# Two-layer diffusion transformer block: pooling mixer, attention, modulated MLPs, final norm

A Trainium2 kernel in Tile, and a series of changes to it. Each change is traced through the code, then its result is given.

For the first layer, `ada0_products(b)` loads modulation weights by DMA, multiplies them with `s_w` on the PE and copies the result into a `row`; `ada0_done(b, row)` transposes that row and writes columns `4 * b` to `4 * b + 3` of `mod[0]`. Blocks 2 and 3 also yield `am[0][0]`, blocks 4 and 5 yield `gp`, blocks 8 and 9 yield `am[0][1]`, and blocks 6 and 7 are the shifts that the unit loop reads from columns 24 to 31. The mixer transposes the input, normalises it, multiplies it by band matrices in `pool_tile`, mixes it in `mix` and adds it to `h_lat` and `h_ctx` through `gp`; MLPs with high and low F32R parts, attention and a final norm follow. Dependencies between engines come from the order in which the code accesses each tile, and slots of one tag are given at first write. The PE follows the written order through the mixer, and DVE and Activation join it from the tail to `by_hand.close()`.

## The inputs

The reference program's inputs, by name, type and shape:

~~~text
x: float32 [1, 512, 1024]
c: float32 [1, 1024]
ctx: float32 [1, 256, 1024]
c_ctx: float32 [1024]
ada_w: float32 [2, 1024, 6144]
ada_b: float32 [2, 6144]
norm_g: float32 [2, 2, 1024]
mlp_w1: float32 [2, 1024, 4096]
mlp_w2: float32 [2, 4096, 1024]
pool_w: float32 [1, 4, 256, 256]
pool_scale: float32 [1, 1024]
attn_w_qkv: float32 [1, 1024, 2048]
attn_w_o: float32 [1, 1024, 1024]
attn_q_g: float32 [1, 128]
attn_k_g: float32 [1, 128]
gm_w_in: float32 [0, 1024, 4096]
gm_ln_g: float32 [0, 2048]
gm_ln_b: float32 [0, 2048]
gm_ws: float32 [0, 8, 128, 128]
gm_bs: float32 [0, 8, 128]
gm_w_out: float32 [0, 2048, 1024]
final_g: float32 [1024]
~~~

## The kernel

This version passes the check below. Parts that the changes do not touch are left out, as marked.

~~~python
import math
from contextlib import ExitStack
import concourse.bass as bass
import concourse.tile as tile
from concourse import mybir
from concourse._compat import with_exitstack
F32 = mybir.dt.float32
F32R = mybir.dt.float32r
AF = mybir.ActivationFunctionType
ALU = mybir.AluOpType
AX = mybir.AxisListType
P = 128
D = 1024
KT = D // P
SEQ = 512
CTX = 256
T = SEQ + CTX
FF = 4096
CH = 256
NCH = FF // CH
HD = 128
NH = 8
NKV = 4
EPS = 1e-6
WINDOWS = (2, 4, 8, 16)
PAD = 8
PADW = PAD + SEQ + PAD + CTX + PAD
LAT0 = PAD
CTX0 = PAD + SEQ + PAD
GRID_W = 64
PASSES = ((0, 0), (0, 1), (1, 0))
CG = 4
ADA_1 = (0, 2, 4, 5, 6, 1, 7, 3, 8, 9, 10, 11)
STRASSEN_FROM = (5, 4)
BEHIND = 600
@with_exitstack
def dit_block_kernel(ctx: ExitStack, tc: tile.TileContext, xT, cols, adab, adaw, w1, w2, wqkv, wo,
# ... lines 38 to 40 left out
    def sb(stack, name, bufs):
        return stack.enter_context(tc.tile_pool(name=name, bufs=bufs))
# ... lines 43 to 51 left out
    mm, aux = (ctx.enter_context(tc.tile_pool(name=n, bufs=b, space=bass.MemoryType.PSUM))
# ... lines 53 to 58 left out
    def new(p, shape, dt, tag, bufs=None):
        uid[0] += 1
        kw = {"bufs": bufs} if bufs else {}
        return p.tile(shape, dt, tag=tag, name=f"{tag}{uid[0]}", **kw)
    def ps_mm():
        return new(mm, [P, 1024], F32, "mm")
    def ps_aux():
        return new(aux, [P, 512], F32, "aux")
    def hilo(hi, lo, src, lo_eng=dve):
        act.activation(hi, src, AF.Copy)
        lo_eng.tensor_tensor(lo, src, hi.bitcast(F32), op=ALU.subtract)
    ident = const.tile([P, P], F32, tag="ident", name="ident")
    nc.sync.dma_start(ident, eye)
    pcol = const.tile([P, 8, KT], F32, tag="pcol", name="pcol")
    nc.sync.dma_start(pcol, cols)
    h_lat = big.tile([P, KT, SEQ], F32, tag="h_lat", name="h_lat")
    h_ctx = big.tile([P, KT, CTX], F32, tag="h_ctx", name="h_ctx")
    praw = (praws, [P, 1024], F32, "praw")
    ada_acc = ada_r = None
    edges = pp.tile([P, 4, 2, PAD], F32, tag="edges", name="edges")
# ... lines 79 to 82 left out
    bcol = pp.tile([P, 2, 48], F32, tag="bcol", name="bcol")
# ... lines 84 to 88 left out
    pw = pp.tile([P, KT, 256], F32, tag="pw", name="pw")
# ... lines 90 to 95 left out
    ones_r = const.tile([P, P], F32R, tag="ones", name="ones")
# ... lines 97 to 100 left out
    neghalf = const.tile([P, 8], F32, tag="neghalf", name="neghalf")
    pool.memset(neghalf, -0.5)
    mod = [const.tile([P, 48, 2], F32, tag=f"mod{i}", name=f"mod{i}") for i in range(2)]
    dve.tensor_copy(mod[1], bcol[:, 1].unsqueeze(2).to_broadcast([P, 48, 2]))
    am = [[const.tile([P, KT, 2], F32, tag=f"am{i}{j}", name=f"am{i}{j}") for j in range(2)] for i in range(2)]
    gp = const.tile([P, KT, 2], F32, tag="gp", name="gp")
    s_f = const.tile([P, KT, 2], F32, tag="s_f", name="s_f")
    cc = pcol[:, 6:8, :].rearrange("p s k -> p k s")
    th = new(sm, [P, KT, 2], F32, "sm16", 2)
    act.activation(th, cc, AF.Tanh, scale=0.5)
    th2 = new(sm, [P, KT, 2], F32, "sm16", 2)
    dve.scalar_tensor_tensor(th2, th, 1.0, cc, op0=ALU.add, op1=ALU.mult)
    dve.tensor_scalar(s_f, th2, 0.5, None, op0=ALU.mult)
    s_w = new(pp, [P, KT, P // CG], F32, "s_w")
    dve.memset(s_w, 0.0)
    dve.tensor_copy(s_w[:, :, :2], s_f)
    def load_w(src, lo_eng=dve, ring=None, raw=None):
        t = new(wp, [P, 2, 1024], F32R, "w")
        if raw is None:
            raw = new(*(ring or (raws, [P, 1024], F32, "raw")))
            nc.sync.dma_start(raw, src)
        hilo(t[:, 0], t[:, 1], raw, lo_eng)
        return t
    def a_scale(i, j, k0, k1):
        ns = 1 if i and j else 2
        g = pcol[:, 2 * i + j, k0:k1].unsqueeze(2).to_broadcast([P, k1 - k0, ns])
        s = (1 + 3 * j) * 8
        dve.scalar_tensor_tensor(am[i][j][:, k0:k1, :ns], mod[i][:, s + k0 : s + k1, :ns], 1.0, g, op0=ALU.add, op1=ALU.mult)
    def ada_done(i, b):
        k0 = 4 * (b % 2)
        if b // 2 in (1, 4):
            a_scale(i, b // 2 // 3, k0, k0 + 4)
        if i == 0 and b // 2 == 2:
            g = pcol[:, 4, k0 : k0 + 4].unsqueeze(2).to_broadcast([P, 4, 2])
            dve.tensor_tensor(gp[:, k0 : k0 + 4], mod[0][:, 16 + k0 : 20 + k0], g, op=ALU.mult)
    def ada0_block(b):
        ada0_done(b, ada0_products(b))
    def ada0_products(b):
        ps = ps_aux()
        for u in range(4):
            if (b, u) in ((5, 3), (9, 3)):
                t = new(raws, [P, 1024], F32, "raw")
                nc.sync.dma_start(t, adaw[0, b, u])
            elif b in landing:
                t = landing[b][:, u]
                nc.sync.dma_start(t, adaw[0, b, u])
            elif early:
                t = early.pop(0)
            else:
                t = new(*praw)
                nc.sync.dma_start(t, adaw[0, b, u])
            for kk in range(2):
                kt = 2 * u + kk
                o = kt % CG * (P // CG)
                pe.matmul(ps[o : o + P // CG, :512], s_w[:, kt], t[:, kk * 512 : kk * 512 + 512],
                          start=kt < CG, stop=kt >= KT - CG)
        row = new(sc, [P, 512], F32, "sc")
        act.activation(row, ps[:, :512], AF.Copy)
        return row
    def ada0_done(b, row):
        pt = ps_aux()
        for c in range(4):
            pe.transpose(pt[:, c * P : c * P + P], row[:, c * P : c * P + P], ident)
        tmp = new(sm, [P, 4, 2], F32, "sm8")
        sums = pt.rearrange("p (c j s) -> p c s j", c=4, j=CG)[:, :, :2]
        dve.tensor_reduce(tmp, sums, axis=AX.X, op=ALU.add)
        bias = bcol[:, 0, 4 * b : 4 * b + 4].unsqueeze(2).to_broadcast([P, 4, 2])
        dve.tensor_tensor(mod[0][:, 4 * b : 4 * b + 4], tmp, bias, op=ALU.add)
        ada_done(0, b)
    def ada1_block(b):
        streams = (0, 1) if b < 4 else (0,)
        acc = ada_acc
        for u in range(4):
            t = new(*praw)
            nc.sync.dma_start(t, adaw[1, b, u])
            for kk in range(2):
                w = t[:, kk * 512 : kk * 512 + 512]
                kt = 2 * u + kk
                for s in streams:
                    scal = s_f[:, kt, s : s + 1]
                    if kt == 0:
                        dve.tensor_scalar(acc[:, s], w, scal, None, op0=ALU.mult)
                    else:
                        dve.scalar_tensor_tensor(acc[:, s], w, scal, acc[:, s], op0=ALU.mult, op1=ALU.add)
        yield
        rows = []
        for s in streams:
            r = ada_r
            hilo(r[0], r[1], acc[:, s])
            ps = ps_aux()
            for x in range(2):
                pe.matmul(ps, ones_r, r[x], start=x == 0, stop=x == 1)
            row = new(sc, [1, 512], F32, "sc")
            act.activation(row, ps[:1], AF.Copy)
            rows.append(row)
        yield
        for s, row in zip(streams, rows):
            pt = ps_aux()
            for c in range(4):
                pe.transpose(pt[:, c : c + 1], row[:, c * P : c * P + P], ident[:1, :1])
            x = mod[1][:, 4 * b : 4 * b + 4, s]
            dve.tensor_tensor(x, pt[:, :4], x, op=ALU.add)
        ada_done(1, b)
    def hs(k0, k1, c0, n):
        if c0 < SEQ:
            return h_lat[:, k0:k1, c0 : c0 + n]
        return h_ctx[:, k0:k1, c0 - SEQ : c0 - SEQ + n]
    def new_m(name, ctx_too=True):
        parts = [[big.tile([P, KT, SEQ], F32R, tag=t, name=f"{name}_{t}") for t in ("m_hi", "m_lo")]]
        if ctx_too:
            parts.append([[mc.tile([P, 4, CTX], F32R, tag="mc", name=f"{name}_c{x}{i}") for i in range(2)] for x in range(2)])
        return parts
    def ms(m, x, k, c0, n):
        if c0 < SEQ:
            return m[0][x][:, k, c0 : c0 + n]
        k0, k = (k.start // 4, slice(k.start % 4, (k.stop - 1) % 4 + 1)) if isinstance(k, slice) else (k // 4, k % 4)
        return m[1][x][k0][:, k, c0 - SEQ : c0 - SEQ + n]
    def squares(acc, k, w, c0, n, place=None):
        if acc is None:
            acc = new(accp[0], [P, w, n], F32, accp[1]) if place is None else place
            act.activation(acc, hs(k, k + w, c0, n), AF.Square)
        else:
            sq = new(sc, [P, w, n], F32, "sc")
            act.activation(sq, hs(k, k + w, c0, n), AF.Square)
            dve.tensor_tensor(acc, acc, sq, op=ALU.add)
        return acc
    def all_squares(c0, n, place=None, k1=KT):
        acc, w = None, 512 // n if place is None else place.shape[1]
        for k in range(0, k1, w):
            acc = squares(acc, k, w, c0, n, place)
        return acc
    def rstd_cols(n, accs, ps):
        m = n // P
        sums = [acc[:, j] for acc in accs for j in range(acc.shape[1])]
        for i in range(m):
            for j, x in enumerate(sums):
                pe.matmul(ps[:, i : i + 1], x[:, i * P : i * P + P], ones[:, :1], start=j == 0, stop=j == len(sums) - 1)
        var = new(sm, [P, m], F32, "sm8")
        dve.tensor_scalar(var, ps[:, :m], 1.0 / D, EPS, op0=ALU.mult, op1=ALU.add)
        rr = new(sm, [P, m], F32, "sm8")
        pool.tensor_tensor(rr, var, neghalf[:, :m], op=ALU.pow)
        return rr
    def spread_rstd(n, accs, bank=None):
        ps, o = (ps_aux(), 256) if bank else (ps_mm(), 512)
        rr = rstd_cols(n, accs, ps)
        return spread(rr, n, ps[:, o : o + n])
    def spread(rr, n, ps):
        for i in range(n // P):
            pe.matmul(ps[:, i * P : i * P + P], rr[:, i : i + 1].to_broadcast([P, P]), ident, start=True, stop=True)
        return ps
    def rstd(c0, n, acc=None, place=None, bank=None):
        ps = spread_rstd(n, [all_squares(c0, n) if acc is None else acc], bank)
        rb = new(rbp[0], [P, n], F32, rbp[1]) if place is None else place
        act.activation(rb, ps, AF.Copy)
        return rb
    def modulated(i, j, ranges, m, both=True):
        for k in range(0, KT, 2):
            for c0, n, rb in ranges:
                s = 0 if c0 < SEQ else 1
                w = 512 // n
                for k0 in range(k, k + 2, w):
                    t = new(sc, [P, w, n], F32, "sc")
                    dve.tensor_tensor(t, hs(k0, k0 + w, c0, n), rb.unsqueeze(1).to_broadcast([P, w, n]), op=ALU.mult)
                    for x in range(w):
                        a, b = am[i][j][:, k0 + x, s : s + 1], mod[i][:, 24 * j + k0 + x, s : s + 1]
# ... lines 266 to 270 left out
            yield
    def norm_steps(i, j, c0, n, m, acc=None, place=None, bank=None):
        rb = rstd(c0, n, acc, place, bank)
        yield
        yield from modulated(i, j, [(c0, n, rb)], m)
    def step(steps):
        while steps:
            try:
                next(steps[0])
                return
            except StopIteration:
                steps.pop(0)
    def run(*steps):
        steps = list(steps)
        while steps:
            step(steps)
    def add_gated(dt, ps, gate, c0, n):
        s = 0 if c0 < SEQ else 1
        h = hs(dt, dt + 1, c0, n)[:, 0]
        dve.scalar_tensor_tensor(h, ps, gate[:, dt, s : s + 1], h, op0=ALU.mult, op1=ALU.add)
    def blocks_of(ranges):
        for c0, n in ranges:
            while n > 0:
                k = min(n, 512 - c0 % 512)
                yield c0, k
                c0, n = c0 + k, n - k
    def m1_chunk(ws, outs, m, groups):
# ... lines 298 to 302 left out
        for ranges in groups:
            for w, ps in zip(ws, pss):
                for k in range(KT):
                    for wx in range(2):
                        lhs = w[:, wx, k * P : k * P + P]
                        for ax in range(2 - wx):
                            for c0, cn in blocks_of(ranges):
                                pe.matmul(ps[:, c0 : c0 + cn], lhs, ms(m, ax, k, c0, cn),
                                          start=k + wx + ax == 0, stop=k == KT - 1 and wx == 1)
        m1_done(outs, pss)
    def m1_done(outs, pss):
        for a, ps in zip(outs, pss):
            n = ps.shape[1]
            r = new(rp, [P, T], F32, "r")[:, :n]
            act.activation(r, ps, AF.Relu)
            hi = a[:, 0, :n]
            act.activation(hi, r, AF.Square)
            act.activation(r, r, AF.Square)
            dve.tensor_tensor(a[:, 1, :n], r, hi.bitcast(F32), op=ALU.subtract)
    def strassen_inputs(m, xs, tmp, cuts):
        def quarter(i, j):
            return [m[0][x][:, 4 * i : 4 * i + 4, 256 * j : 256 * j + 256] for x in range(2)]
        def total(dst, a, b, op):
            s, e = (new(tmp[0], [P, 4, 256], F32, tmp[1]) for _ in range(2))
            with tc.high_priority(offset=-BEHIND):
                for o, x in ((s, 0), (e, 1)):
                    dve.tensor_tensor(o, a[x].bitcast(F32), b[x].bitcast(F32), op=op)
                dve.tensor_tensor(s, s, e, op=ALU.add)
                hilo(dst[0], dst[1], s)
        b11, b12, b21, b22 = (quarter(i, j) for i in range(2) for j in range(2))
        b7, b6, b1 = ([t[:, x] for x in range(2)] for t in xs)
        sums = ((b7, b21, b22, ALU.add), (b6, b11, b12, ALU.add), (b1, b11, b22, ALU.add),
                (b12, b12, b22, ALU.subtract), (b21, b21, b11, ALU.subtract))
        def steps(todo):
            for x in todo:
                total(*x)
                yield
        return (b22, b12, b21, b11, b7, b6, b1), [steps(sums[i:j]) for i, j in zip((0,) + cuts, cuts + (5,))]
    def m1_strassen(raw, inputs, a, op, m=None):
        op, eng = op(), pool if m else dve
        a11, a12, a21, a22 = (raw[:, i, 512 * j : 512 * j + 512] for i in range(2) for j in range(2))
        ps, px, py = ps_mm(), ps_aux(), ps_aux()
        places = [ps[:, i * 256 : i * 256 + 256] for i in range(4)] + [px[:, :256], px[:, 256:], py[:, :256]]
        parts = [(a11, a12, ALU.add, -1), (a11, None, None, 1), (a22, None, None, 1), (a21, a22, ALU.add, -1),
                 (a12, a22, ALU.subtract, 1), (a21, a11, ALU.subtract, 1), (a11, a22, ALU.add, 1)]
        if m:
            parts += [(a12, None, None, 1), (a21, None, None, 1)]
        got = []
        for n, (x, y, how, sign) in enumerate(parts):
            w = op(n)
            got.append(w)
            if y is not None:
                t = new(sc, [P, 512], F32, "sc")
                eng.tensor_tensor(t, x, y, op=how)
                x = t
            if sign > 0:
                hilo(w[:, 0], w[:, 1], x, eng if n == 6 else dve)
            else:
                act.activation(w[:, 0], x, AF.Copy, scale=-1.0)
                dve.scalar_tensor_tensor(w[:, 1], x, -1.0, w[:, 0].bitcast(F32), op0=ALU.mult, op1=ALU.subtract)
            if n < 7:
                for k in range(4):
                    for wx in range(2):
                        for ax in range(2 - wx):
                            pe.matmul(places[n], w[:, wx, k * P : k * P + P], inputs[n][ax][:, k],
                                      start=k + wx + ax == 0, stop=k == 3 and wx == 1)
        q = ps.rearrange("p (q n) -> p q n", q=4)
        t = new(sc, [P, 2, 256], F32, "sc")
        act.activation(t, q[:, 0::3], AF.Copy)
        c, d = (new(rp, [P, T], F32, "r")[:, :512].rearrange("p (q n) -> p q n", q=2) for _ in range(2))
        dve.tensor_tensor(c, q[:, 1:3], t, op=ALU.subtract)
        for i in range(2):
            dve.tensor_tensor(d[:, i], q[:, 2 - i], t[:, i], op=ALU.add)
        dve.tensor_tensor(d, d, px.rearrange("p (q n) -> p q n", q=2), op=ALU.add)
        dve.tensor_tensor(d, d, py[:, :256].unsqueeze(1).to_broadcast([P, 2, 256]), op=ALU.add)
        blocks = a.rearrange("p t x (b n) -> p (t x b) n", n=256)
        todo = [(c, c, 1, 5), (d, d, 0, 7)]
        if m:
            pc = ps_aux()
            for t, ws in enumerate(((got[1], got[7]), (got[8], got[2]))):
                for k in range(KT):
                    for wx in range(2):
                        for ax in range(2 - wx):
                            pe.matmul(pc[:, t * 256 : t * 256 + 256], ws[k // 4][:, wx, k % 4 * P : k % 4 * P + P],
                                      ms(m, ax, k, SEQ, CTX), start=k + wx + ax == 0, stop=k == KT - 1 and wx == 1)
            todo.append((new(sc, [P, 2, 256], F32, "sc"), pc.rearrange("p (q n) -> p q n", q=2), 2, 6))
        for r, src, o, stride in todo:
            hi, lo = (blocks[:, o + x : o + x + stride + 1 : stride] for x in (0, 3))
            act.activation(r, src, AF.Relu)
            act.activation(hi, r, AF.Square)
            act.activation(r, r, AF.Square)
            dve.tensor_tensor(lo, r, hi.bitcast(F32), op=ALU.subtract)
    beside = []
    def m2_chunk(ws, a, gate, ranges, side=None, start=(), at=6, each=None):
# ... lines 397 to 474 left out
    bands = pp.tile([P, 4, 3, P + 2 * PAD], F32, tag="bands", name="bands")
    steps = [pp.tile([P, P + 4 * PAD], F32, tag=f"step{i}", name=f"step{i}") for i in range(3)]
# ... lines 477 to 480 left out
    for g, win in enumerate(WINDOWS):
# ... lines 482 to 486 left out
        for e in range(3):
            todo = [(bands[:, g, e, 1:], cur[:, PAD + 1 : 3 * PAD + P], PAD + 1)]
            if e:
                o = PAD if e == 1 else P
                v = new(sm, [P, PAD], F32, "sm8")
                dve.tensor_tensor(v, cur[:, PAD + o : 2 * PAD + o], edges[:, g, e - 1], op=ALU.mult)
                todo.append((bands[:, g, e, o : o + PAD], v, PAD + o))
            for dst, src, o in todo:
                dve.scalar_tensor_tensor(dst, src, 1.0 / win, steps[0][:, o : o + dst.shape[1]], op0=ALU.mult, op1=ALU.subtract)
    segs = ((0, 0, SEQ), (1, SEQ, CTX))
    by_hand = ExitStack()
    by_hand.enter_context(tc.manual_schedule(engines={mybir.EngineType.PE}))
    turned = [big.tile([P, 4, D], F32, tag=t, name=f"turned_{t}") for t in ("m_hi", "m_lo")]
    accs = [None, None]
    for k in range(0, KT, 2):
        for s, c0, n in segs:
            ps = ps_aux() if s else ps_mm()
            for i in range(n // P):
                for kk in range(2):
                    pe.transpose(ps[:, i * 256 + kk * P : i * 256 + kk * P + P], hs(k + kk, k + kk + 1, c0 + i * P, P)[:, 0], ident)
            dst, src = turned[s][:, : n // P, k * P : k * P + 256], ps.rearrange("p (i c) -> p i c", c=256)
            if s:
                dve.tensor_copy(dst, src)
                accs[s] = squares(accs[s], k, 2, c0, n)
            else:
                act.activation(dst, src, AF.Copy)
                for kk in range(2):
                    accs[s] = squares(accs[s], k + kk, 1, c0, n)
    for s, c0, n in segs:
        rr = rstd_cols(n, [accs[s]], ps_aux())
        for i in range(n // P):
            t = turned[s][:, i]
            if i % 2:
                act.activation(t, t, AF.Copy, scale=rr[:, i : i + 1])
            else:
                dve.tensor_scalar(t, t, rr[:, i : i + 1], None, op0=ALU.mult)
    pooled = [new(ap_, [P, 2, 2, T], F32, "act").rearrange("p a b n -> p (a b) n") for _ in range(2)]
    def pool_tile(k):
        g, ps = k // 2, ps_mm()
        w = WINDOWS[g] // 2
        for s, c0, n in segs:
            for i in range(n // P):
                e = 1 if i == 0 else 2 if i == n // P - 1 else 0
                a = PAD if e == 1 else PAD + 1 - w
                b = PAD + P if e == 2 else PAD + P + w
                o = c0 + i * P - PAD
                pe.matmul(ps[:, o + a : o + b], turned[s][:, i, k * P : k * P + P], bands[:, g, e, a:b],
                          start=i == 0, stop=i == n // P - 1, skip_group_check=True)
        dst = pooled[k // 4][:, k % 4]
        if k % 2:
            act.activation(dst, ps[:, :T], AF.Copy)
        else:
            dve.tensor_copy(dst, ps[:, :T])
    aw = [new(wp, [P, KT, 256], F32, "w") for _ in range(2)]
    def scaled_weights(k0, k1):
        for k in range(k0, k1):
            act.activation(aw[0][:, k], pw[:, k], AF.Copy, scale=am[0][0][:, k, 0:1])
            dve.tensor_scalar(aw[1][:, k], pw[:, k], am[0][0][:, k, 1:2], None, op0=ALU.mult)
    accs = [None, None]
    def mix(dt):
        ps = ps_mm()
        for s, c0, n in segs:
            for kc in range(2):
                k = dt // 2 * 2 + kc
                pe.matmul(ps[:, c0 : c0 + n], aw[s][:, k, dt % 2 * P : dt % 2 * P + P], pooled[k // 4][:, k % 4, c0 : c0 + n],
                          start=kc == 0, stop=kc == 1)
        return ps
    tails = []
    def mixed(dt, ps):
        for s, c0, n in segs:
            add_gated(dt, ps[:, c0 : c0 + n], gp, c0, n)
            if dt < KT - 1:
                accs[s] = squares(accs[s], dt, 1, c0, n)
            else:
                tails.append(new(sc, [P, 1, n], F32, "sc"))
                act.activation(tails[s], hs(dt, dt + 1, c0, n), AF.Square)
    row = ada0_products(2)
    pool_tile(0)
    ada0_done(2, row)
    scaled_weights(0, 4)
    for k in range(1, 8):
        pool_tile(k)
    for b, tag in ((6, "m_hi"), (8, "m_lo")):
        landing[b] = big.tile([P, 4, D], F32, tag=tag, name=f"block{b}")
    for dt in range(8):
        if dt % 2 == 0:
            b = (4, 3, 5, 6)[dt // 2]
            row = ada0_products(b)
        if dt == KT - 1:
            ws = [load_w(w1[0, t]) for t in range(2)]
        ps = mix(dt)
        if dt % 2 == 0:
            ada0_done(b, row)
            if b == 3:
                scaled_weights(4, 8)
        mixed(dt, ps)
    row = ada0_products(8)
    by_hand.enter_context(tc.manual_schedule(engines={mybir.EngineType.DVE, mybir.EngineType.Activation}))
    stats = ps_aux()
    rrs = [rstd_cols(n, [accs[s], tails[s]], stats[:, 4 * s : 4 * s + n // P]) for s, _, n in segs]
    ada0_done(8, row)
    row = ada0_products(7)
    rbs = [spread(rrs[s], n, ps_aux()[:, :n]) for s, _, n in segs]
    m = new_m("m")
    units = [u for k in range(0, KT, 2) for u in ((0, k, 1), (0, k + 1, 1), (1, k, 2))]
    act0 = new(ap_, [P, 2, 2, T], F32R, "act")
    pss = [ps_mm()[:, :T] for _ in range(2)]
    held = {}
    def normed(u):
        s, k, w = units[u]
        _, c0, n = segs[s]
        t = held[u] = new(sc, [P, w, n], F32, "sc")
        if s:
            dve.tensor_tensor(t, hs(k, k + w, c0, n), rbs[s].unsqueeze(1).to_broadcast([P, w, n]), op=ALU.mult)
        else:
            dve.scalar_tensor_tensor(t[:, 0], hs(k, k + 1, c0, n)[:, 0], am[0][1][:, k, :1], rbs[s], op0=ALU.mult, op1=ALU.mult)
    def moved(u):
        s, k, w = units[u]
        _, c0, n = segs[s]
        t, hi = held[u], ms(m, 0, slice(k, k + w), c0, n)
        if s:
            for x in range(w):
                act.activation(t[:, x], t[:, x], AF.Identity, scale=am[0][1][:, k + x, 1:2], bias=mod[0][:, 24 + k + x, 1:2])
            act.activation(hi, t, AF.Copy)
        else:
            act.activation(hi, t, AF.Identity, bias=mod[0][:, 24 + k, :1])
    def used(u):
        s, k0, w = units[u]
        _, c0, n = segs[s]
        k = slice(k0, k0 + w)
        t, hi, lo = held.pop(u), ms(m, 0, k, c0, n).bitcast(F32), ms(m, 1, k, c0, n)
        if s:
            dve.tensor_tensor(lo, t, hi, op=ALU.subtract)
        else:
            dve.scalar_tensor_tensor(lo, t, mod[0][:, 24 + k0, :1], hi, op0=ALU.add, op1=ALU.subtract)
        for k in range(k0, k0 + w):
            for wt, ps in zip(ws, pss):
                for wx in range(2):
                    for ax in range(2 - wx):
                        pe.matmul(ps[:, c0 : c0 + n], wt[:, wx, k * P : k * P + P], ms(m, ax, k, c0, n),
                                  start=k + wx + ax == 0, stop=k == KT - 1 and wx == 1)
    for u in range(len(units) + 2):
        if u < len(units):
            normed(u)
        if 0 < u <= len(units):
            moved(u - 1)
        if u > 1:
            used(u - 2)
        if u == 1:
            last = ada0_products(9)
            ada0_done(7, row)
        elif u == 3:
            ada0_done(9, last)
    ws = [load_w(w1[0, 2 + t]) for t in range(2)]
    by_hand.close()
    m1_done([act0[:, t] for t in range(2)], pss)
    def rest_of_shift():
        rest = s_w[:, :, :2]
        dve.tensor_tensor(rest, mod[0][:, :KT], mod[0][:, :KT], op=ALU.subtract)
        ps = ps_aux()
        for kc in range(2):
            for g in range(4):
                o = g * (P // CG)
                pe.matmul(ps[o : o + P // CG, :256], s_w[:, 2 * g + kc], pw[:, 2 * g + kc], start=kc == 0, stop=kc == 1)
        row = new(sc, [P, 256], F32, "sc")
        act.activation(row, ps[:, :256], AF.Copy)
        pt = ps_aux()
        for d in range(2):
            pe.transpose(pt[:, d * P : d * P + P], row[:, d * P : d * P + P], ident)
        left = new(sm, [P, 4, 2, 2], F32, "sm16", 2)
        dve.tensor_tensor(left, pt[:, :256].rearrange("p (d g s) -> p g d s", d=2, g=4)[:, :, :, :2],
                          gp.rearrange("p (g d) s -> p g d s", d=2), op=ALU.mult)
        for k in range(KT):
            for s, c0, n in segs:
                h = hs(k, k + 1, c0, n)[:, 0]
                act.activation(h, h, AF.Identity, bias=left[:, k // 2, k % 2, s : s + 1])
    def between0(c):
        if c == 0:
            ada0_block(10)
            ada0_block(11)
        if c == 1:
            ada0_block(0)
            ada0_block(1)
            rest_of_shift()
        if 2 <= c < 14:
            beside.append(ada1_block(ADA_1[c - 2]))
            step(beside)
    parts = {}
    def lazy_m(name, ctx_too):
        if name not in parts:
            parts[name] = new_m(name, ctx_too)
        return parts[name]
    spot = {}
    def to_attn(c0, n):
        def place():
            if c0 not in spot:
                if c0 == SEQ:
                    spot[c0] = new(mc, [P, 2, 2, n], F32, "mc")
                else:
                    t = new(ap_, [P, 4, 2, n], F32, "act")
                    spot[0], spot[256] = t[:, :2], t[:, 2:]
            return spot[c0]
        def each(dt):
            if dt % 2:
                squares(place()[:, 0] if dt > 1 else None, dt - 1, 2, c0, n, place()[:, 0])
        def after():
            yield from norm_steps(1, 0, c0, n, lazy_m("a", True), place()[:, 0], place()[:, 1, 0])
# ... lines 694 to 696 left out
    def strassen0(m):
# ... lines 698 to 701 left out
        xs = [xsp.tile([P, 2, 4, 256], F32R, tag=f"xs{i}", name=f"xs0{i}") for i in range(3)]
        praw = (raws, [P, 1024], F32, "raw")
        ada_acc = new(mc, [P, 2, 512], F32, "mc")
        ada_r = [xsp.tile([P, 512], F32R, tag=f"ada{x}", name=f"ada{x}") for x in range(2)]
        def op():
            got = {}
            def tile_of(n):
                for key, pair in (("a", (1, 2)), ("b", (7, 8))):
                    if n in pair:
                        if key not in got:
                            got[key] = new(wp, [P, 2, 2, 512], F32R, "w")
                        return got[key][:, n - pair[0]]
                return new(opp, [P, 2, 512], F32R, "op")
            return tile_of
# ... lines 716 to 722 left out
    kk = kvp.tile([P, 2, NKV, T], F32R, tag="k", name="k")
    v = kvp.tile([P, 2, 6, NKV * HD], F32R, tag="v", name="v")
    tabs = big.tile([P, 4, 4, HD], F32, tag="h_ctx", name="tabs")
    scale = HD ** -0.5
    def project(ws, ps, width, tt):
        for k in range(KT):
            u, o = k * width // 1024, k * width % 1024
            for ax in range(2):
                lhs = ms(am_, ax, k, tt * P, P)
                for wx in range(2 - ax):
                    pe.matmul(ps, lhs, ws[u][:, wx, o : o + width], start=k + ax + wx == 0, stop=k == KT - 1 and ax == 1)
    def inv_rms(x, n):
        sq = new(sc, [P, n, HD], F32, "sc")
        ss = new(sm, [P, n], F32, "sm8")
        for i in range(n):
            act.activation(sq[:, i], x[:, i], AF.Square, accum_out=ss[:, i : i + 1])
        dve.tensor_scalar(ss, ss, 1.0 / HD, EPS, op0=ALU.mult, op1=ALU.add)
        rr = new(sm, [P, n], F32, "rr", 4)
        pool.tensor_tensor(rr, ss, neghalf[:, :n], op=ALU.pow)
        return rr
    def rotated(ps, kind, t0, t, h):
        x = new(sc, [P, t, h, HD], F32, "sc")
        y = new(sc, [P, t, h, HD], F32, "sc")
        cos, sin = (tabs[:, 2 * kind + i, t0 : t0 + t] for i in range(2))
        p = ps.rearrange("p (t h c) -> p t h c", t=t, h=h)
        dve.tensor_tensor(x, p, cos.unsqueeze(2).to_broadcast([P, t, h, HD]), op=ALU.mult)
        for i, o in ((0, 64), (64, 0)):
            dve.tensor_tensor(y[:, :, :, i : i + 64], p[:, :, :, o : o + 64],
                              sin[:, :, i : i + 64].unsqueeze(2).to_broadcast([P, t, h, 64]), op=ALU.mult)
        dve.tensor_tensor(x, x, y, op=ALU.add)
        return x
# ... lines 754 to 771 left out
    def v_tile(ws, tt):
        ps = ps_aux()
        project(ws, ps, NKV * HD, tt)
        hilo(v[:, 0, tt], v[:, 1, tt], ps)
# ... lines 776 to 793 left out
    def scores(g, half, i, st):
        j, qq = i // 2, i % 2
        q, sr = qs[g, half]
        c = 2 * qq + j
        ps = ps_mm()
        for n, (qx, kx) in enumerate(PASSES):
            lhs = q[:, qx, j, qq * P : qq * P + P]
            pe.matmul(ps[:, :SEQ], lhs, kk[:, kx, g, :SEQ], start=n == 0, stop=n == 2)
            pe.matmul(ps[:, SEQ:T], lhs, kk[:, kx, g, SEQ:], start=n == 0, stop=n == 2)
        mx = new(sm, [P, 1], F32, "mx")
        dve.tensor_reduce(mx, ps[:, :T], axis=AX.X, op=ALU.max)
        nb = new(sm, [P, 1], F32, "nb")
        dve.tensor_tensor(nb, mx, sr[:, 1, c : c + 1], op=ALU.mult)
        pr = new(rp, [P, T], F32, "r")
        rs = new(sm, [P, 1], F32, "rs")
        act.activation(pr, ps[:, :T], AF.Exp, scale=sr[:, 0, c : c + 1], bias=nb, accum_out=rs)
        ri = new(sm, [P, 1], F32, "ri")
        dve.reciprocal(ri, rs)
        dve.tensor_scalar(pr, pr, ri, None, op0=ALU.mult)
        st[i] = pr
    def turn(i, st):
        if i % 2 == 0:
            st["pT", i // 2] = new(ap_, [P, 2, 6, 256], F32R, "act")
        pT, pr, qq = st["pT", i // 2], st.pop(i), i % 2
        for b in range(2):
            pt = ps_aux()
            for k in range(3):
                o = (3 * b + k) * P
                pe.transpose(pt[:, k * P : k * P + P], pr[:, o : o + P], ident)
            hi, lo = (pT[:, x, 3 * b : 3 * b + 3, qq * P : qq * P + P] for x in range(2))
            hilo(hi, lo, pt[:, : 3 * P].rearrange("p (k q) -> p k q", k=3))
    def values(g, j, st):
        if j == 0:
            st["o"] = new(mc, [P, 2, 2, 256], F32R, "mc")
        o, pT = st["o"], st.pop(("pT", j))
        po = ps_aux()
        for px in range(2):
            for k in range(6):
                for vx in range(2 - px):
                    pe.matmul(po[:, :256], v[:, vx, k, g * HD : g * HD + HD], pT[:, px, k],
                              start=k + vx + px == 0, stop=k == 5 and px == 1)
        hilo(o[:, 0, j], o[:, 1, j], po[:, :256])
# ... lines 836 to 850 left out
    def to_mlp(c0, n):
        return norm_steps(1, 1, c0, n, lazy_m("m2", False), bank=c0 > 0)
    TILES = (4, 5, 0, 1, 2, 3)
# ... lines 854 to 858 left out
    gk = const.tile([P, HD], F32, tag="gk", name="gk")
    nc.sync.dma_start(gk, gvec[:, 2])
    for x in (2, 3, 0, 1):
        dve.tensor_tensor(tabs[:, x], angles[:, x % 2], grow[:, x].unsqueeze(1).to_broadcast([P, 4, HD]), op=ALU.mult)
    def q_fill(g, ws):
        return [q_steps(ws, half, (g, half)) for half in range(2)]
    qs = {}
    ks = [k_tile(ws, tt) for tt in TILES]
    for n, x in enumerate(ks):
        next(x)
        if n > 1:
# ... lines 870 to 874 left out
    prev = ks[5]
    fill = q_fill(0, [load_w(wqkv[8 + u]) for u in range(2)])
    ws = []
    for n in range(2):
        next(fill[n])
        next(fill[n])
        run(prev)
        next(fill[n])
        prev = fill[n]
        ws.extend(load_w(wqkv[4 + 2 * n + u]) for u in range(2))
    st, late, pend, wos = {}, [], [], None
    for n, tt in enumerate(TILES):
        v_tile(ws, tt)
        run(prev)
        if n in (2, 4):
            scores(0, 0, n // 2 - 1, st)
    fill = []
    for n in range(8 * NKV):
        g, half, i = n // 8, n // 4 % 2, n % 4
        if i == 0 and half == 0 and g + 1 < NKV:
            fill = q_fill(g + 1, [load_w(wqkv[8 + 2 * (g + 1) + u], pool) for u in range(2)])
        if 0 < n < 8 * NKV - 1:
            scores((n + 1) // 8, (n + 1) // 4 % 2, (n + 1) % 4, st)
        if i < 2 or g == NKV - 1:
            step(late)
            step(late)
        elif i == 2:
            step(fill[:1])
            step(fill[:1])
        if i == 1 and n > 1:
            run(*prev)
        if half == 0 and i == 1:
            wos = [load_w(wo[2 * g + j], (dve, pool)[j]) for j in range(2)]
        if pend:
            pend.pop()()
        turn(i, st)
        def pair_done(g=g, half=half, i=i, ws=wos):
            values(g, i // 2, st)
            if i == 3:
                late.append(out_steps(half, st["o"], ws, to_mlp if g == NKV - 1 else None))
        if i % 2:
            pend.append(pair_done)
        if i == 3:
            prev, fill = fill[:1], fill[1:]
    pend.pop()()
    run(*late)
    scope.close()
    scope = ExitStack()
# ... lines 923 to 925 left out
    def strassen1(m):
        def op():
            spare = new(big, [P, 2, 2, 512], F32R, "h_ctx")
            return lambda n: new(mc, [P, 2, 512], F32R, "mc") if n < 5 else spare[:, n - 5]
        xs = [xsp.tile([P, 2, 4, 256], F32R, tag=f"xs{i}", name=f"xs{i}") for i in range(3)]
        return STRASSEN_FROM[1], strassen_inputs(m, xs, (mc, "mc"), (1, 3)), lambda: new(fin, [P, 2, 1024], F32, "fin"), op
    def finish(c0, n):
        got = {}
        def each(dt):
            if dt == 0:
                got["t"] = new(fin, [P, KT, n], F32, "fin")
            got["acc"] = squares(got.get("acc"), dt, 1, c0, n)
        def after():
            rb, t, eng = spread_rstd(n, [got["acc"]]), got["t"], dve
            for k in range(KT):
                act.activation(t[:, k], hs(k, k + 1, c0, n)[:, 0], AF.Copy, scale=pcol[:, 5, k : k + 1])
            if c0 == 0:
                src, rb, eng = rb, new(rp, [P, n], F32, "r"), pool
                act.activation(rb, src, AF.Copy)
            for k in range(0, KT, 2):
                eng.tensor_tensor(t[:, k : k + 2], t[:, k : k + 2], rb.unsqueeze(1).to_broadcast([P, 2, n]), op=ALU.mult)
                nc.sync.dma_start(out[:, k : k + 2, c0 : c0 + n], t[:, k : k + 2])
                yield
# ... lines 949 to 951 left out
def _col(a):
    import numpy as np
    a = np.asarray(a)
    return np.moveaxis(a.reshape(a.shape[:-1] + (a.shape[-1] // P, P)), -1, 0)
def _halves(a):
    return a.reshape(a.shape[:-1] + (-1, 2, 2, 32)).swapaxes(-3, -2).reshape(a.shape)
# ... lines 958 to 995 left out
def kernel(**inputs):
# ... lines 997 to 1001 left out
    for i, a in enumerate(arrays_of(inputs)):
        named[f"in_{i}_dram"] = a
        args.append(nc.dram_tensor(f"in_{i}_dram", a.shape, F32, kind="ExternalInput").ap())
    args.append(nc.dram_tensor("out_0_dram", (P, KT, SEQ), F32, kind="ExternalOutput").ap())
# ... lines 1006 to 1011 left out
~~~

## The check

Each version is built for the chip and then run in the instruction-level simulator with its race detector on. The run must end, and the outputs must be finite and agree with the reference within bounds. A version can fail by a data race (a PSUM bank conflict among them), a semaphore race, a deadlock, NaN or inf, wrong values, a read of memory that it has not written, or a refusal by the build. The simulator fills memory that was never written with NaN and refuses most reads of bytes that still belong to an earlier tile. Tile gives a tile its slot at its first write; tiles of one tag take their slots in the order in which the code first writes them, while other ready work may be reordered; a deadlock over slots is found when the kernel is built.

## Change 1, to the kernel above

~~~diff
--- before.py
+++ after.py
@@ -139,7 +139,7 @@
         ps = ps_aux()
         for u in range(4):
             if (b, u) in ((5, 3), (9, 3)):
-                t = new(raws, [P, 1024], F32, "raw")
+                t = new(mc, [P, 1024], F32, "mc")
                 nc.sync.dma_start(t, adaw[0, b, u])
             elif b in landing:
                 t = landing[b][:, u]
~~~

The change moves the landing tile of the fourth load of blocks 5 and 9 in `ada0_products` from the `raw` ring to a tile tagged `mc` in pool `mc`. Two things are to be checked: whether an `mc` slot can be had at the first write of each tile, given the `mc` tiles of `new_m`, and whether the remaining `raw` tiles still get slots in written order.

Each `mc` tile of `new_m` is `[P, 4, CTX]` in F32R, 4096 bytes per partition, and the landing tile `[P, 1024]` in F32 has the same size. `m1_strassen` reads all four tiles of `m` through `ms(m, ax, k, SEQ, CTX)`, so the pool has at least four slots. First writes come in this order: block 5's tile at `dt == 4`, block 9's at `u == 1`, then the four of `m` in `moved(2)` at `u == 3`, `used(2)` at `u == 4`, `moved(8)` at `u == 9` and `used(8)` at `u == 10`. With four slots, two of the four of `m` take over the landing tiles' slots. The two matmuls that read each landing tile stand on the PE before `used(0)` and need nothing of `m`, so both slots come free.

`load_w` requests `raw` tiles, and each is released by the two reads in `hilo`. The diff takes two tiles out of the `raw` sequence and adds none. The remaining tiles keep their relative order and each waits for releases that do not depend on a later `raw` tile.

Verdict: it passes the check.

Result: the version passed the check.

## Change 2, to the kernel above

~~~diff
--- before.py
+++ after.py
@@ -584,9 +584,10 @@
     by_hand.enter_context(tc.manual_schedule(engines={mybir.EngineType.DVE, mybir.EngineType.Activation}))
     stats = ps_aux()
     rrs = [rstd_cols(n, [accs[s], tails[s]], stats[:, 4 * s : 4 * s + n // P]) for s, _, n in segs]
+    ada0_done(6, row)
+    row = ada0_products(8)
+    rbs = [spread(rrs[s], n, ps_aux()[:, :n]) for s, _, n in segs]
     ada0_done(8, row)
-    row = ada0_products(7)
-    rbs = [spread(rrs[s], n, ps_aux()[:, :n]) for s, _, n in segs]
     m = new_m("m")
     units = [u for k in range(0, KT, 2) for u in ((0, k, 1), (0, k + 1, 1), (1, k, 2))]
     act0 = new(ap_, [P, 2, 2, T], F32R, "act")
@@ -634,7 +635,6 @@
             used(u - 2)
         if u == 1:
             last = ada0_products(9)
-            ada0_done(7, row)
         elif u == 3:
             ada0_done(9, last)
     ws = [load_w(w1[0, 2 + t]) for t in range(2)]
~~~

The change replaces the tail's calls for blocks 8 and 7 with `ada0_done(6, row)`, `ada0_products(8)` and `ada0_done(8, row)`, and drops `ada0_done(7, row)` from the unit loop. Two things are to be checked: whether `row` holds the product of the block named in each `ada0_done` call, and whether every column of `mod[0]` that `moved` and `used` read as a shift has been written.

`row` is set by `row = ada0_products(8)` just before DVE and Activation join the by-hand schedule. The new `ada0_done(6, row)` therefore transposes block 8's row, adds block 6's bias and overwrites `mod[0][:, 24:28]`, which the loop had filled at `dt == 6`. Block 8 is then formed again, and `ada0_done(8, row)` receives its own row.

`ada0_done(b, row)` writes columns `4 * b` to `4 * b + 3`. The calls ahead of `u == 7` are for blocks 2, 4, 3, 5, 6, 6, 8 and, at `u == 3`, 9. They cover columns 8 to 27 and 32 to 39. Columns 28 to 31 are block 7's, and the diff removes both its product and its call.

`units[6]` is `(0, 4, 1)`, so `moved(6)` at `u == 7` executes `act.activation(hi, t, AF.Identity, bias=mod[0][:, 24 + k, :1])` with `k` equal to 4. It reads column 28 of `mod[0]`, which was never written. The wrong shift in columns 24 to 27 is a second fault, but it would show only when outputs are compared, after this read.

Verdict: it reads memory that it has not written, or goes out of bounds.

Result: the version read memory that it had not written, or went out of bounds.

~~~text
RuntimeError: Attempt to read data for sbuf tensor mod0_134 (id: 22) accessed memory that's uninitialized
~~~

## Change 3, on top of change 1

~~~diff
--- before.py
+++ after.py
@@ -215,14 +215,14 @@
             return m[0][x][:, k, c0 : c0 + n]
         k0, k = (k.start // 4, slice(k.start % 4, (k.stop - 1) % 4 + 1)) if isinstance(k, slice) else (k // 4, k % 4)
         return m[1][x][k0][:, k, c0 - SEQ : c0 - SEQ + n]
-    def squares(acc, k, w, c0, n, place=None):
+    def squares(acc, k, w, c0, n, place=None, eng=dve):
         if acc is None:
             acc = new(accp[0], [P, w, n], F32, accp[1]) if place is None else place
             act.activation(acc, hs(k, k + w, c0, n), AF.Square)
         else:
             sq = new(sc, [P, w, n], F32, "sc")
             act.activation(sq, hs(k, k + w, c0, n), AF.Square)
-            dve.tensor_tensor(acc, acc, sq, op=ALU.add)
+            eng.tensor_tensor(acc, acc, sq, op=ALU.add)
         return acc
     def all_squares(c0, n, place=None, k1=KT):
         acc, w = None, 512 // n if place is None else place.shape[1]
@@ -520,73 +520,88 @@
                 act.activation(t, t, AF.Copy, scale=rr[:, i : i + 1])
             else:
                 dve.tensor_scalar(t, t, rr[:, i : i + 1], None, op0=ALU.mult)
-    pooled = [new(ap_, [P, 2, 2, T], F32, "act").rearrange("p a b n -> p (a b) n") for _ in range(2)]
+    pooled = {}
     def pool_tile(k):
-        g, ps = k // 2, ps_mm()
+        g = k // 2
+        if k % 2:
+            places = [ps_aux(), ps_aux()[:, :CTX]]
+        else:
+            ps = ps_mm()
+            places = [ps[:, :SEQ], ps[:, SEQ:T]]
         w = WINDOWS[g] // 2
         for s, c0, n in segs:
             for i in range(n // P):
                 e = 1 if i == 0 else 2 if i == n // P - 1 else 0
                 a = PAD if e == 1 else PAD + 1 - w
                 b = PAD + P if e == 2 else PAD + P + w
-                o = c0 + i * P - PAD
-                pe.matmul(ps[:, o + a : o + b], turned[s][:, i, k * P : k * P + P], bands[:, g, e, a:b],
+                o = i * P - PAD
+                pe.matmul(places[s][:, o + a : o + b], turned[s][:, i, k * P : k * P + P], bands[:, g, e, a:b],
                           start=i == 0, stop=i == n // P - 1, skip_group_check=True)
-        dst = pooled[k // 4][:, k % 4]
-        if k % 2:
-            act.activation(dst, ps[:, :T], AF.Copy)
-        else:
-            dve.tensor_copy(dst, ps[:, :T])
-    aw = [new(wp, [P, KT, 256], F32, "w") for _ in range(2)]
-    def scaled_weights(k0, k1):
-        for k in range(k0, k1):
-            act.activation(aw[0][:, k], pw[:, k], AF.Copy, scale=am[0][0][:, k, 0:1])
-            dve.tensor_scalar(aw[1][:, k], pw[:, k], am[0][0][:, k, 1:2], None, op0=ALU.mult)
+        return k, places
+    def scaled(k, places):
+        if k % 2 == 0:
+            pooled[k // 2] = new(ap_, [P, 2, 2, T], F32R, "act")
+        for s, c0, n in segs:
+            hi, lo = (pooled[k // 2][:, k % 2, x, c0 : c0 + n] for x in range(2))
+            a = am[0][0][:, k, s : s + 1]
+            act.activation(hi, places[s], AF.Copy, scale=a)
+            dve.scalar_tensor_tensor(lo, places[s], a, hi.bitcast(F32), op0=ALU.mult, op1=ALU.subtract)
+    aw = [new(wp, [P, KT, 256], F32R, "w") for _ in range(2)]
+    for k in range(0, KT, 4):
+        hilo(aw[0][:, k : k + 4], aw[1][:, k : k + 4], pw[:, k : k + 4])
     accs = [None, None]
     def mix(dt):
         ps = ps_mm()
-        for s, c0, n in segs:
-            for kc in range(2):
-                k = dt // 2 * 2 + kc
-                pe.matmul(ps[:, c0 : c0 + n], aw[s][:, k, dt % 2 * P : dt % 2 * P + P], pooled[k // 4][:, k % 4, c0 : c0 + n],
-                          start=kc == 0, stop=kc == 1)
+        for n, (kc, (wx, ax)) in enumerate((kc, p) for kc in range(2) for p in PASSES):
+            lhs = aw[wx][:, dt // 2 * 2 + kc, dt % 2 * P : dt % 2 * P + P]
+            for s, c0, w in segs:
+                pe.matmul(ps[:, c0 : c0 + w], lhs, pooled[dt // 2][:, kc, ax, c0 : c0 + w], start=n == 0, stop=n == 5)
         return ps
     tails = []
     def mixed(dt, ps):
         for s, c0, n in segs:
             add_gated(dt, ps[:, c0 : c0 + n], gp, c0, n)
             if dt < KT - 1:
-                accs[s] = squares(accs[s], dt, 1, c0, n)
+                accs[s] = squares(accs[s], dt, 1, c0, n, eng=pool)
             else:
                 tails.append(new(sc, [P, 1, n], F32, "sc"))
                 act.activation(tails[s], hs(dt, dt + 1, c0, n), AF.Square)
     row = ada0_products(2)
-    pool_tile(0)
+    tile0 = pool_tile(0)
     ada0_done(2, row)
-    scaled_weights(0, 4)
-    for k in range(1, 8):
-        pool_tile(k)
-    for b, tag in ((6, "m_hi"), (8, "m_lo")):
-        landing[b] = big.tile([P, 4, D], F32, tag=tag, name=f"block{b}")
+    scaled(*tile0)
+    scaled(*pool_tile(1))
+    row = ada0_products(4)
+    scaled(*pool_tile(2))
+    ada0_done(4, row)
+    scaled(*pool_tile(3))
     for dt in range(8):
-        if dt % 2 == 0:
-            b = (4, 3, 5, 6)[dt // 2]
-            row = ada0_products(b)
-        if dt == KT - 1:
+        ps = mix(dt)
+        if dt in (0, 3):
+            row = ada0_products(3 + 2 * (dt > 0))
+        elif dt == 4:
+            ada0_done(5, row)
+        mixed(dt, ps)
+        if dt == 1:
+            ada0_done(3, row)
+        if dt in (1, 2, 3, 4):
+            scaled(*pool_tile(dt + 3))
+        if dt == 4:
+            for b, tag in ((6, "m_hi"), (8, "m_lo")):
+                landing[b] = big.tile([P, 4, D], F32, tag=tag, name=f"block{b}")
             ws = [load_w(w1[0, t]) for t in range(2)]
-        ps = mix(dt)
-        if dt % 2 == 0:
-            ada0_done(b, row)
-            if b == 3:
-                scaled_weights(4, 8)
-        mixed(dt, ps)
-    row = ada0_products(8)
+        if dt == 5:
+            row = ada0_products(7)
+        elif dt == 6:
+            ada0_done(7, row)
+    row = ada0_products(6)
     by_hand.enter_context(tc.manual_schedule(engines={mybir.EngineType.DVE, mybir.EngineType.Activation}))
     stats = ps_aux()
     rrs = [rstd_cols(n, [accs[s], tails[s]], stats[:, 4 * s : 4 * s + n // P]) for s, _, n in segs]
+    ada0_done(6, row)
+    row = ada0_products(8)
+    rbs = [spread(rrs[s], n, ps_aux()[:, :n]) for s, _, n in segs]
     ada0_done(8, row)
-    row = ada0_products(7)
-    rbs = [spread(rrs[s], n, ps_aux()[:, :n]) for s, _, n in segs]
     m = new_m("m")
     units = [u for k in range(0, KT, 2) for u in ((0, k, 1), (0, k + 1, 1), (1, k, 2))]
     act0 = new(ap_, [P, 2, 2, T], F32R, "act")
@@ -634,7 +649,6 @@
             used(u - 2)
         if u == 1:
             last = ada0_products(9)
-            ada0_done(7, row)
         elif u == 3:
             ada0_done(9, last)
     ws = [load_w(w1[0, 2 + t]) for t in range(2)]
~~~

The change splits the pooled tiles and mixing weights into high and low F32R parts, scales the pooled tiles instead of the weights, reorders the `ada0` blocks, and moves a sum to `pool`. Two things are to be checked: whether the `am[0][0]` and `gp` columns are written before `scaled` and `mixed` read them, and whether each `act`, `m_hi` and `m_lo` slot is released before its next tile's first write.

`ada0_done(2, row)` stands before `scaled(*tile0)` and fills `am[0][0]` columns 0 to 3; `ada0_done(3, row)` at `dt == 1` stands before that trip's `scaled(*pool_tile(dt + 3))` and fills 4 to 7. `gp` columns 0 to 3 come from `ada0_done(4, row)` ahead of the loop. Columns 4 to 7 come from `ada0_done(5, row)` at `dt == 4`, one line above `mixed(dt, ps)`. Each call takes the row of its own block: 2, 4, 3, 5, 7, 6, 8. Every column is written before its read.

`pooled[j]` is first written by `scaled` of tile 2j and last read by `mix` at 2j + 1. `pooled[2]` starts at `dt == 1` behind `mix(1)`, and `pooled[3]` at `dt == 3` behind `mix(3)`, so two `act` slots suffice, as many as the earlier code held at once. `turned` is last read by `pool_tile(7)` at `dt == 4`. `landing[6]` and `landing[8]` are first written later, in `ada0_products(6)` and `ada0_products(8)`, whose matmuls precede `moved(0)` and `used(0)`, the first writers of `m`.

Verdict: it passes the check.

Result: the version passed the check.

## Change 4, on top of change 3

~~~diff
--- before.py
+++ after.py
@@ -579,11 +579,11 @@
         ps = mix(dt)
         if dt in (0, 3):
             row = ada0_products(3 + 2 * (dt > 0))
-        elif dt == 4:
-            ada0_done(5, row)
         mixed(dt, ps)
         if dt == 1:
             ada0_done(3, row)
+        elif dt == 4:
+            ada0_done(5, row)
         if dt in (1, 2, 3, 4):
             scaled(*pool_tile(dt + 3))
         if dt == 4:
@@ -906,7 +906,7 @@
     for n in range(8 * NKV):
         g, half, i = n // 8, n // 4 % 2, n % 4
         if i == 0 and half == 0 and g + 1 < NKV:
-            fill = q_fill(g + 1, [load_w(wqkv[8 + 2 * (g + 1) + u], pool) for u in range(2)])
+            fill = q_fill(g + 1, [load_w(wqkv[8 + 2 * (g + 1) + u]) for u in range(2)])
         if 0 < n < 8 * NKV - 1:
             scores((n + 1) // 8, (n + 1) // 4 % 2, (n + 1) % 4, st)
         if i < 2 or g == NKV - 1:
@@ -918,7 +918,7 @@
         if i == 1 and n > 1:
             run(*prev)
         if half == 0 and i == 1:
-            wos = [load_w(wo[2 * g + j], (dve, pool)[j]) for j in range(2)]
+            wos = [load_w(wo[2 * g + j]) for j in range(2)]
         if pend:
             pend.pop()()
         turn(i, st)
~~~

The change moves `ada0_done(5, row)` from before `mixed(dt, ps)` to after it at `dt == 4`, and gives the low halves of the attention weights in `load_w` to the default `dve`. Two things are to be checked: whether the `gp` column that `mixed` reads at each `dt` has been written by then, and whether the `w` tiles still get slots in an order that lets the attention loop proceed.

`gp[:, 0:4]` is written by `ada0_done(4, row)` ahead of the loop, and `mixed` at `dt` 0 to 3 reads those four columns. `gp[:, 4:8]` is written inside `ada_done(0, 5)`, where `k0 = 4 * (b % 2)` gives 4, and that is reached only from `ada0_done(5, row)`. At `dt == 4` the code now runs `mixed(dt, ps)` first. Its `add_gated` hands `gate[:, dt, s : s + 1]`, which is `gp[:, 4, 0:1]`, to `dve.scalar_tensor_tensor`.

The write stands after the read in the code, so the dependency between them only holds the write back until the read is over. It cannot bring the value forward. The read of column 4 therefore meets bytes of `gp` that were never written, and the run stops there. On a chip, the gate would be whatever those bytes held.

In the attention loop the `load_w` calls keep their number and order. Activation still makes the first write of each `w` tile, and only the low half moves from GpSimd to DVE. The slot order is the same, and that code lies well behind the faulting read.

Verdict: it reads memory that it has not written, or goes out of bounds.

Result: the version read memory that it had not written, or went out of bounds.

~~~text
RuntimeError: Attempt to read data for sbuf tensor gp_141 (id: 28) accessed memory that's uninitialized
~~~

## Change 5, on top of change 3

~~~diff
--- before.py
+++ after.py
@@ -649,6 +649,7 @@
             used(u - 2)
         if u == 1:
             last = ada0_products(9)
+            ada0_done(7, row)
         elif u == 3:
             ada0_done(9, last)
     ws = [load_w(w1[0, 2 + t]) for t in range(2)]
@@ -906,7 +907,7 @@
     for n in range(8 * NKV):
         g, half, i = n // 8, n // 4 % 2, n % 4
         if i == 0 and half == 0 and g + 1 < NKV:
-            fill = q_fill(g + 1, [load_w(wqkv[8 + 2 * (g + 1) + u], pool) for u in range(2)])
+            fill = q_fill(g + 1, [load_w(wqkv[8 + 2 * (g + 1) + u]) for u in range(2)])
         if 0 < n < 8 * NKV - 1:
             scores((n + 1) // 8, (n + 1) // 4 % 2, (n + 1) % 4, st)
         if i < 2 or g == NKV - 1:
@@ -918,7 +919,7 @@
         if i == 1 and n > 1:
             run(*prev)
         if half == 0 and i == 1:
-            wos = [load_w(wo[2 * g + j], (dve, pool)[j]) for j in range(2)]
+            wos = [load_w(wo[2 * g + j]) for j in range(2)]
         if pend:
             pend.pop()()
         turn(i, st)
~~~

The change adds `ada0_done(7, row)` at `u == 1` of the unit loop and gives the low halves of the attention weights in `load_w` to the default `dve`. Two things are to be checked: whether `row` holds block 7's product at `u == 1`, and whether the `w` tiles still get slots in an order that lets the attention loop proceed.

In the tail, `row = ada0_products(8)` is the last assignment to `row`, and `ada0_done(8, row)` uses it. At `u == 1` the product of block 9 goes to `last`, so `row` still holds block 8's product. The new `ada0_done(7, row)` transposes that row again, adds block 7's bias and writes `mod[0][:, 28:32]`. Those columns already held block 7's shift from the call at `dt == 6`, so a right value is overwritten.

`units[6]` is `(0, 4, 1)`, and `moved(6)` comes at `u == 7`, behind the overwrite. From there `moved` reads columns 28 to 31 for `k` 4 to 7 in both segments, and `used` reads them in the first. Half of the eight feature tiles entering the first MLP carry a scale product in place of their shift. Every byte read has been written, so the run ends, and the error travels through `h_lat` to the output.

The `load_w` calls of the attention loop keep their number and order, Activation still writes the high half first, and only the low half's engine changes. The `w` slots are requested in the same order, so the loop proceeds and delivers wrong values.

Verdict: it gives wrong values.

Result: the version gave wrong values.

~~~text
output 0 (1, 512, 1024): relative error 7.195e-02 (under 2e-2 is asked for); farthest at (0, 169, 98): -3.666727304458618 for -9.851951599121094
~~~

## Change 6, on top of change 3

~~~diff
--- before.py
+++ after.py
@@ -339,7 +339,7 @@
                 yield
         return (b22, b12, b21, b11, b7, b6, b1), [steps(sums[i:j]) for i, j in zip((0,) + cuts, cuts + (5,))]
     def m1_strassen(raw, inputs, a, op, m=None):
-        op, eng = op(), pool if m else dve
+        op = op()
         a11, a12, a21, a22 = (raw[:, i, 512 * j : 512 * j + 512] for i in range(2) for j in range(2))
         ps, px, py = ps_mm(), ps_aux(), ps_aux()
         places = [ps[:, i * 256 : i * 256 + 256] for i in range(4)] + [px[:, :256], px[:, 256:], py[:, :256]]
@@ -353,10 +353,10 @@
             got.append(w)
             if y is not None:
                 t = new(sc, [P, 512], F32, "sc")
-                eng.tensor_tensor(t, x, y, op=how)
+                pool.tensor_tensor(t, x, y, op=how)
                 x = t
             if sign > 0:
-                hilo(w[:, 0], w[:, 1], x, eng if n == 6 else dve)
+                hilo(w[:, 0], w[:, 1], x, pool if n == 6 else dve)
             else:
                 act.activation(w[:, 0], x, AF.Copy, scale=-1.0)
                 dve.scalar_tensor_tensor(w[:, 1], x, -1.0, w[:, 0].bitcast(F32), op0=ALU.mult, op1=ALU.subtract)
@@ -562,7 +562,7 @@
         for s, c0, n in segs:
             add_gated(dt, ps[:, c0 : c0 + n], gp, c0, n)
             if dt < KT - 1:
-                accs[s] = squares(accs[s], dt, 1, c0, n, eng=pool)
+                accs[s] = squares(accs[s], dt, 1, c0, n)
             else:
                 tails.append(new(sc, [P, 1, n], F32, "sc"))
                 act.activation(tails[s], hs(dt, dt + 1, c0, n), AF.Square)
@@ -577,15 +577,18 @@
     scaled(*pool_tile(3))
     for dt in range(8):
         ps = mix(dt)
-        if dt in (0, 3):
-            row = ada0_products(3 + 2 * (dt > 0))
-        elif dt == 4:
-            ada0_done(5, row)
+        if dt == 0:
+            row = ada0_products(3)
+        elif dt == 3:
+            row = ada0_products(5)
         mixed(dt, ps)
-        if dt == 1:
-            ada0_done(3, row)
         if dt in (1, 2, 3, 4):
-            scaled(*pool_tile(dt + 3))
+            tile = pool_tile(dt + 3)
+            if dt == 1:
+                ada0_done(3, row)
+            elif dt == 3:
+                ada0_done(5, row)
+            scaled(*tile)
         if dt == 4:
             for b, tag in ((6, "m_hi"), (8, "m_lo")):
                 landing[b] = big.tile([P, 4, D], F32, tag=tag, name=f"block{b}")
~~~

The change gives the operand sums of `m1_strassen` to `pool` in both uses, returns the sum of squares in `mixed` to `dve`, and places `ada0_done(3, row)` and `ada0_done(5, row)` between `pool_tile` and `scaled`. Two things are to be checked: whether the `am[0][0]` and `gp` columns are written before `scaled` and `mixed` read them, and whether every operand given to `pool` lies in SBUF.

At `dt == 1` the order is `pool_tile(4)`, `ada0_done(3, row)`, `scaled(*tile)`. The row was set by `ada0_products(3)` at `dt == 0`, and the call fills `am[0][0]` columns 4 to 7 just before `scaled` reads column 4. At `dt == 3`, `row = ada0_products(5)` precedes `ada0_done(5, row)`, which fills `gp` columns 4 to 7; `mixed(4)` reads column 4 one trip later. `pool_tile(4)` and `pool_tile(6)` hold an `mm` tile across the call, while `ada0_done` takes an `aux` one, so neither waits for the other's slot.

The Trainium skill's page "PSUM — Partial Sum Buffer" states that neither GpSimd nor DMA can reach PSUM. With `m` set, these sums were already on `pool`. The new case is `strassen1`: its `raw` is a `fin` tile, from a pool whose tiles `finish` stores by DMA, hence SBUF. The sums go to `sc`, whose rows serve as matmul operands, also SBUF. At `n == 6` the low half goes to `spare` in `big`, a pool that takes DMA landings. Every `pool` operand lies in SBUF.

Verdict: it passes the check.

Result: the version passed the check.

## Change 7, on top of change 3

~~~diff
--- before.py
+++ after.py
@@ -339,7 +339,7 @@
                 yield
         return (b22, b12, b21, b11, b7, b6, b1), [steps(sums[i:j]) for i, j in zip((0,) + cuts, cuts + (5,))]
     def m1_strassen(raw, inputs, a, op, m=None):
-        op, eng = op(), pool if m else dve
+        op = op()
         a11, a12, a21, a22 = (raw[:, i, 512 * j : 512 * j + 512] for i in range(2) for j in range(2))
         ps, px, py = ps_mm(), ps_aux(), ps_aux()
         places = [ps[:, i * 256 : i * 256 + 256] for i in range(4)] + [px[:, :256], px[:, 256:], py[:, :256]]
@@ -353,10 +353,10 @@
             got.append(w)
             if y is not None:
                 t = new(sc, [P, 512], F32, "sc")
-                eng.tensor_tensor(t, x, y, op=how)
+                pool.tensor_tensor(t, x, y, op=how)
                 x = t
             if sign > 0:
-                hilo(w[:, 0], w[:, 1], x, eng if n == 6 else dve)
+                hilo(w[:, 0], w[:, 1], x, pool if n == 6 else dve)
             else:
                 act.activation(w[:, 0], x, AF.Copy, scale=-1.0)
                 dve.scalar_tensor_tensor(w[:, 1], x, -1.0, w[:, 0].bitcast(F32), op0=ALU.mult, op1=ALU.subtract)
@@ -577,15 +577,18 @@
     scaled(*pool_tile(3))
     for dt in range(8):
         ps = mix(dt)
-        if dt in (0, 3):
-            row = ada0_products(3 + 2 * (dt > 0))
-        elif dt == 4:
-            ada0_done(5, row)
+        if dt == 0:
+            row = ada0_products(3)
+        elif dt == 3:
+            row = ada0_products(5)
         mixed(dt, ps)
-        if dt == 1:
-            ada0_done(3, row)
         if dt in (1, 2, 3, 4):
-            scaled(*pool_tile(dt + 3))
+            tile = pool_tile(dt + 3)
+            if dt == 1:
+                ada0_done(3, row)
+            elif dt == 3:
+                ada0_done(5, row)
+            scaled(*tile)
         if dt == 4:
             for b, tag in ((6, "m_hi"), (8, "m_lo")):
                 landing[b] = big.tile([P, 4, D], F32, tag=tag, name=f"block{b}")
@@ -598,10 +601,9 @@
     by_hand.enter_context(tc.manual_schedule(engines={mybir.EngineType.DVE, mybir.EngineType.Activation}))
     stats = ps_aux()
     rrs = [rstd_cols(n, [accs[s], tails[s]], stats[:, 4 * s : 4 * s + n // P]) for s, _, n in segs]
-    ada0_done(6, row)
-    row = ada0_products(8)
+    ada0_done(8, row)
+    row = ada0_products(7)
     rbs = [spread(rrs[s], n, ps_aux()[:, :n]) for s, _, n in segs]
-    ada0_done(8, row)
     m = new_m("m")
     units = [u for k in range(0, KT, 2) for u in ((0, k, 1), (0, k + 1, 1), (1, k, 2))]
     act0 = new(ap_, [P, 2, 2, T], F32R, "act")
@@ -649,6 +651,7 @@
             used(u - 2)
         if u == 1:
             last = ada0_products(9)
+            ada0_done(7, row)
         elif u == 3:
             ada0_done(9, last)
     ws = [load_w(w1[0, 2 + t]) for t in range(2)]
~~~

The change gives `m1_strassen`'s operand sums to `pool`, places `ada0_done(3, row)` and `ada0_done(5, row)` before `scaled`, and makes the tail call `ada0_done(8, row)` and `ada0_products(7)` and the unit loop call `ada0_done(7, row)`. Two things are to be checked: whether the `am[0][0]` and `gp` columns are written before they are read, and whether `row` matches the block named in each `ada0_done` call, with none of blocks 6 to 8 left out.

`ada0_done(3, row)` runs at `dt == 1` between `pool_tile(4)` and `scaled(*tile)`, so `am[0][0]` columns 4 to 7 exist before `scaled` reads column 4. `ada0_done(5, row)` runs at `dt == 3`, so `gp` columns 4 to 7 exist before `mixed(4)`. Both sets of columns are written in time.

Before the tail, `row = ada0_products(6)` is the last assignment. `ada0_done(8, row)` therefore places block 6's product, with block 8's bias, in `mod[0][:, 32:36]`. Then `row` becomes block 7's product, though block 7 was already done at `dt == 6`. The calls ahead of `moved(0)` are for blocks 2, 4, 3, 5, 7 and 8, covering columns 8 to 23 and 28 to 35. Block 6's columns 24 to 27 are left out.

`units[0]` is `(0, 0, 1)`, and `moved(0)` at `u == 1` passes `bias=mod[0][:, 24 + k, :1]` with `k` 0. It reads column 24 of `mod[0]`, never written. The false scale in `am[0][1]` is a second fault, but `normed(0)` reads written bytes there, so only the output comparison would show it, after the run has stopped.

Verdict: it reads memory that it has not written, or goes out of bounds.

Result: the version read memory that it had not written, or went out of bounds.

~~~text
RuntimeError: Attempt to read data for sbuf tensor mod0_134 (id: 22) accessed memory that's uninitialized
~~~
